# A change to a kernel

A Trainium2 kernel in raw Bass. Each change is traced through the code before it is run; then its result is given, and at the end why.

## The inputs

From the reference program:

~~~python
D_MODEL = 1024
BATCH = 1
SEQ = 256
DEPTH = 2
GRID_W = 64
CTX_LEN = 256
EPS = 1e-6
N_HEADS = 8
Q_LORA = 384
KV_LORA = 256
QK_NOPE = 64
QK_ROPE = 32
V_HEAD = 64
ROPE_BASE = 10000.0
Q_BLOCK = 128
ATTN_SCALE = (QK_NOPE + QK_ROPE) ** -0.5
HY_WIDTH = 512
HY_EMB = 17
HY_FILTER_HIDDEN = 64
HY_DECAY_MIN = -math.log(1e-2) / 1.5
HY_DECAY_MAX = -math.log(1e-2) / 0.3
D_FF = 2816
N_EXPERTS = 8
TOP_K = 2
N_DENSE = (DEPTH + 1) // 2
N_MOE = DEPTH // 2
KV_START = Q_LORA
HY_START = KV_START + KV_LORA + QK_ROPE
GATE_START = HY_START + 3 * HY_WIDTH
IN_COLS = GATE_START + 2 * D_MODEL
DEPTH_2 = 1
CHUNK = 64
LEFT_CHUNKS = 8
BAND = (LEFT_CHUNKS + 1) * CHUNK
ATT_HEADS = 8
ATT_HEAD_DIM = 64
ATT_WIDTH = ATT_HEADS * ATT_HEAD_DIM
MAX_REL = 128
LRU_WIDTH = D_MODEL
LRU_BLOCKS = 16
LRU_BLOCK = LRU_WIDTH // LRU_BLOCKS
CONV_WIDTH = 4
LRU_C = 8.0
N_SUB = 3
PROJ_SIZES = (ATT_WIDTH, ATT_WIDTH, ATT_WIDTH, LRU_WIDTH, LRU_WIDTH, D_MODEL, D_MODEL)
def setup_inputs(seed=0):
    out = dict(first_inputs(seed))
    for name, value in second_inputs(seed + 1).items():
        if name != "x":
            out[name + "_2"] = value
    return out
def setup_inputs(seed=0):
    import zlib
    import numpy as np
    out = dict(_drawn_inputs(seed))
    spreads = {}
    factors = {'ctx': 3.884,
     'norm1_g': 4.102,
     'norm2_g': 16.256,
     'q_norm_g': 8.0,
     'kv_norm_g': 8.0,
     'hy_short_b': 5.704,
     'hy_b1': 5.701,
     'hy_b2': 4.954,
     'hy_freq': 8.0,
     'hy_decay': 5.527,
     'final_g': 7.539,
     'norm_post_2': 8.615,
     'conv_b_2': 3.459,
     'lru_ba_2': 59.457,
     'lru_bx_2': 26.516}
    for name, (base, spread) in spreads.items():
        noise = np.random.default_rng([zlib.crc32(name.encode()), seed]).standard_normal(out[name].shape)
        drawn = base * np.exp(spread * noise) if base else spread * noise
        out[name] = __import__('jax').numpy.asarray(drawn.astype(out[name].dtype))
    for name, factor in factors.items():
        out[name] = (out[name] * factor).astype(out[name].dtype)
    return out
~~~

## The kernel

This version passes the check below. Parts that the changes do not touch are left out, as marked.

~~~python
import math
from contextlib import ExitStack
import numpy as np
import concourse.bass as bass
from concourse import mybir
ALU = mybir.AluOpType
ACT = mybir.ActivationFunctionType
AX = mybir.AxisListType
F32 = mybir.dt.float32
F32R = mybir.dt.float32r
U32 = mybir.dt.uint32
P = 128
D = 1024
S = 256
NC = D // P
# ... lines 16 to 19 left out
HY = 512
HYC = HY // P
# ... lines 22 to 24 left out
NE = 8
# ... lines 26 to 49 left out
CAP = P
GB = DFF // 256
PSLOTS = GB * 4 + 2 * GB
EXTRA = 2 * S // (CAP + 1)
PASSES = NE + EXTRA
# ... lines 55 to 102 left out
class Plan:
# ... lines 104 to 115 left out
    def chunk(self, name, owner, tiles=0, mod=False):
        if mod:
            self.mod_end += [self.steps + j + 1 for j in range(NC // 2)]
            self.steps += NC // 2 - 1
        t0 = self.tiles
        t1 = t0 + tiles
        for t in range(t0, t1):
            if t % TPS == TPS - 1 and t != t1 - 1:
                self.steps += 1
                self.slot_end[t // TPS] = self.steps
        self.steps += 1
        if tiles and t1 % TPS == 0:
            self.slot_end[t1 // TPS - 1] = self.steps
        self.order += [("split", s) for s in range(-(-t0 // TPS), -(-t1 // TPS))]
        self.tiles = t1
        self.rank[owner] += 1
        self.name[name] = len(self.c)
        self.c.append(dict(name=name, owner=owner, t0=t0, t1=t1, end=self.steps, rank=self.rank[owner]))
        self.complete.append(t1 // TPS)
# ... lines 135 to 165 left out
            self.c.append(dict(name=f"drained{i}", owner="D", t0=self.tiles, t1=self.tiles, end=self.steps,
                               rank=self.rank["D"]))
            self.name[f"drained{i}"] = len(self.c) - 1
            self.complete.append(self.tiles // TPS)
    def side(self):
        b = self.mods
        if b > NMODB:
            return
        self.order += [("mod", 4 * b + j) for j in range(4)] if b < NMODB else []
        if b:
            self.chunk(f"modT{b-1}", "D")
        if b < NMODB:
            self.chunk(f"mod{b}", "A", mod=True)
        self.mods = b + 1
# ... lines 180 to 184 left out
def make_plan():
# ... lines 186 to 202 left out
    for b in range(FIRST_MOD + 1):
        p.side()
        for name in FILTER_STAGES[b]:
            p.chunk(name, "D")
    for l in range(2):
        L = f"L{l}"
        p.chunk(f"{L}.n1", "D")
        if l == 0:
            for name in SPECTRA:
                p.chunk(name, "A")
        for i in range(KVC):
            p.chunk(f"{L}.kv{i}", "D", NC)
# ... lines 215 to 220 stand in the diff
            p.chunk(f"{L}.uk{i}", "A", KVC)
        for i in range(4):
# ... lines 223 to 238 stand in the diff
            p.chunk(f"{L}.ga{n}", "A", NC)
            p.chunk(f"{L}.ba{n}", "D", 4)
            p.chunk(f"{L}.gh{n}", "A", NC)
            p.chunk(f"{L}.bh{n}", "D", 4)
            p.side()
        for n in range(NC):
            p.chunk(f"{L}.o{n}", "D", NC)
        p.chunk(f"{L}.n2", "D")
# ... lines 247 to 253 left out
        else:
            for q in range(2):
                for f in range(HALF):
                    p.chunk(f"{L}.ff.{q}.g{f}", "A", NC)
                    p.chunk(f"{L}.ff.{q}.u{f}", "D", NC)
# ... lines 259 to 265 stand in the diff
    p.chunk("final", "D")
    for j in range(3):
# ... lines 268 to 270 left out
        else:
            for n in range(8):
                p.chunk(f"B.qk{n}", "A", NC)
            for t in range(2):
                p.chunk(f"B.v{t}", "A", 1 if t == 1 else 31)
# ... lines 276 to 297 left out
def build(nc, io):
# ... lines 299 to 301 left out
    with ExitStack() as ctx:
# ... lines 303 to 311 left out
        hH = sb("hH", [P, NC, 2 * S], F32R)
        early = nc.alloc_sbuf_tensor_at("early", [P, NC * 2 * S], F32, offset=early_at)
        hL = sb("hL", [P, NC, 2 * S], F32R)
        arena_at = -(-nc.sbuf_base // 32) * 32
        arena = sb("arena", [P, ARENA])
# ... lines 317 to 323 left out
        small = sb("small", [P, 104])
# ... lines 325 to 329 left out
        def view(at, n, width, dt=F32):
            v = (arena if dt is F32 else rounded)[:, at:at + n * width]
            return v.rearrange("p (n w) -> p n w", n=n)
        def C(name, a=0, b=None):
            at, w = CST[name]
            return cst[:, at + a:at + (w if b is None else b)]
# ... lines 336 to 342 left out
        pe_step = sem("pe_step")
        act_free = sem("act_free")
# ... lines 345 to 352 left out
        norm_ready = sem("norm_ready")
        nhi_ready = sem("nhi_ready")
        nlo_ready = sem("nlo_ready")
# ... lines 356 to 371 left out
        z_ready = sem("z_ready")
        Y_ready = sem("Y_ready")
        o_ready = sem("o_ready")
        hyhi_ready = sem("hyhi_ready")
        hylo_ready = sem("hylo_ready")
# ... lines 377 to 393 left out
        NORMS = ["L0.n1", "L0.nkv", "L0.nq", "L0.n2", "L1.n1", "L1.nkv", "L1.nq", "L1.n2", "final",
                 "B.pre0", "B.post0", "B.pre1", "B.post1", "B.pre2", "B.post2"]
        NORM_CHUNKS = {n: KVC if "nkv" in n else QC if "nq" in n else NC for n in NORMS}
        def norm_at(label, n=0):
# ... lines 398 to 407 stand in the diff
            return early[0:FH, at:at + n] if l else arena[0:FH, 16384 + at:16384 + at + n]
# ... lines 409 to 411 left out
        def wait_free(eng, name):
            eng.wait_ge(free_of[plan[name]["owner"]], plan[name]["rank"])
# ... lines 414 to 417 left out
        def rank_of(eng, name, q, prior=False):
# ... lines 419 to 488 left out
        def _(pe):
# ... lines 490 to 497 left out
            def lin(name, mov, T, norm=None):
                begin(name)
                c = plan[name]
                for i, t in enumerate(range(c["t0"], c["t1"])):
# ... lines 502 to 507 left out
                    if norm:
                        pe.wait_ge(nlo_ready, split_at(norm, i + 1))
# ... lines 510 to 544 left out
            def side():
                b = mods[0]
                if b > NMODB:
                    return
                if b:
                    mod_turn(b - 1)
                if b < NMODB:
                    mod_block(b)
                mods[0] += 1
# ... lines 554 to 591 left out
            def feed_forward(name, T, t0):
                L = plan.loops[name]
                for sem_, key in ((act_free, "A"), (dve_free, "D")):
# ... lines 595 to 597 left out
                with pe.Fori(0, L["times"]) as q:
                    for c in range(HCHUNKS):
# ... lines 600 to 604 left out
                        elif b < 2 * HALF and b % 2 == 0:
                            pe.wait_ge(act_free, q * HA + (L["A"] + b // 2 + 1))
# ... lines 607 to 612 left out
                        for i in range(nk):
# ... lines 614 to 616 left out
                            if c == 0:
                                pe.wait_ge(nlo_ready, split_at(f"B.pre{name[-1]}", i + 1))
# ... lines 619 to 630 left out
            def experts(hrow):
                pe.wait_ge(act_free, M["A"])
# ... lines 633 to 638 left out
                def one(q, expert):
# ... lines 640 to 709 left out
                pe.wait_ge(act_free, M["A"] + PASSES * per["A"])
                pe.wait_ge(dve_free, M["D"] + PASSES * per["D"])
            pe.wait_ge(cact_ready, 1)
            def filters(stage):
                for l in range(2):
# ... lines 715 to 741 left out
                    if stage == 4:
# ... lines 743 to 745 left out
                        for f in range(4):
                            begin(f"f{l}.K{f}")
                            o = bank(f"f{l}.K{f}")
                            src = hsum if f < 2 else hdif
# ... lines 750 to 762 left out
            for l, q0, T in LAYERS:
                L = f"L{l}"
                allk = lambda k: (hH[:, k, :], hL[:, k, :])
                qk_ = lambda k: (hH[:, k, q0:q0 + T], hL[:, k, q0:q0 + T])
# ... lines 767 to 769 left out
                for i in range(KVC):
                    lin(f"{L}.kv{i}", allk, 512, f"{L}.n1" if i == 0 else None)
# ... lines 772 to 777 stand in the diff
                cqh, cql = view(12288, QC, T, F32R), view(12288 + 1536, QC, T, F32R)
                pe.wait_ge(nlo_ready, split_at(f"{L}.nkv", KVC))
# ... lines 780 to 791 left out
                        mm = pe.matmul(o, xh, wl, start=False, stop=(k == KVC - 1))
                    step(mm)
# ... lines 794 to 799 stand in the diff
                    wait_free(pe, f"{L}.uv{i}")
# ... lines 801 to 805 left out
                for c in range(HYC):
# ... lines 807 to 824 stand in the diff
                        for t in range(2):
# ... lines 826 to 831 stand in the diff
                        for f in range(4):
# ... lines 833 to 839 stand in the diff
                for n in range(NC):
# ... lines 841 to 846 stand in the diff
                for n in range(NC):
# ... lines 848 to 859 stand in the diff
                    hrow = view(2048, 2, D)
# ... lines 861 to 870 left out
                    tri, chosen = arena[:, 14592:14720], small[:, 64:80]
# ... lines 872 to 879 left out
                else:
                    hid = lambda k: (view(FF_AT, HALF, T, F32R)[:, k, :], view(FF_AT + HALF * T, HALF, T, F32R)[:, k, :])
                    for q in range(2):
                        for f in range(HALF):
                            lin(f"{L}.ff.{q}.g{f}", qk_, T, f"{L}.n2" if q + f == 0 else None)
                            lin(f"{L}.ff.{q}.u{f}", qk_, T)
                            side()
# ... lines 887 to 893 stand in the diff
            mean_square("final", view(0, NC, S), NC, S)
            hx = lambda k: (hH[:, k, S:2 * S], hL[:, k, S:2 * S])
# ... lines 896 to 954 left out
            def ahead(name):
                if name[0:2] in ("f0", "f1"):
                    return
                c = plan.name[name]
                done = plan.complete[c - 1] if c else 0
                cap = min(x for x in caps if x >= st["s"])
                for s in range(st["s"], min(cap, max(done + SPL, -(-plan.c[c]["t1"] // TPS)))):
                    one(s)
                    st["s"] = s + 1
# ... lines 964 to 966 left out
        def x_scale(L, which, r, n):
            l = int(L[1])
            i = {(0, 0): 0, (0, 1): 2, (1, 0): 4, (1, 1): 5}[(l, which)]
            return dv[:, i + r, n:n + 1], mod_at(48 * l + 24 * which + n, r)
        @block.scalar
        def _(act):
# ... lines 973 to 976 left out
            def split_hi(s):
# ... lines 978 to 981 left out
                act.activation(whi[:, s % SPL, :], raw[:, g % RAW, :], ACT.Copy).then_inc(hi_ready, 1)
            ahead, st = splitter(split_hi)
            def evac(name, *ops):
                ahead(name)
                wait_chunk(act, name)
                for op in ops:
                    ins = op(bank(name))
                ins.then_inc(act_free, 1)
            def square(src, dst, n):
                act.activation(dst[:, n, :], src[:, n, :], ACT.Square).then_inc(sq_ready, 1)
# ... lines 992 to 995 left out
            def his(label, n_of, src, dst, shift=None, streams=1, beside=()):
                for n in range(n_of):
                    act.wait_ge(norm_ready, norm_at(label, n + 1))
                    if shift is None:
                        ins = act.activation(dst(n), src(n), ACT.Copy)
                    for r in range(streams if shift else 0):
                        c = slice(r * S, (r + 1) * S)
                        ins = act.activation(dst(n)[:, c], src(n)[:, c], ACT.Identity, bias=shift(r, n))
                    ins.then_inc(nhi_ready, 1)
                    if beside:
                        l, f = divmod(n, 4)
                        evac(beside[n], lambda o: act.activation(view(FILTER_AT[l]["E"], 4, 512)[:, f, :], o, ACT.Copy))
            def attention(l, tiles, scale, oh):
# ... lines 1009 to 1014 left out
                def exps(i):
# ... lines 1016 to 1018 left out
                    if l == "B":
                        act.activation(pb[:, i % 4, 0:nk], pb[:, i % 4, 0:nk], ACT.Exp, bias=small[:, j:j + 1],
                                       accum_out=small[:, 2 + j:3 + j]).then_inc(exp_ready, 1)
# ... lines 1022 to 1024 left out
                    act.activation(pb[:, j, 0:nk], bank(f"{l}.S{i}")[:, 0:nk], ACT.Exp, bias=small[:, j:j + 1],
                                   scale=scale, accum_out=small[:, 2 + j:3 + j]).then_inc(act_free, 1)
                exps(0)
                for i in range(n + 1):
                    if i + 1 < n:
                        exps(i + 1)
                    if i < n:
# ... lines 1032 to 1035 left out
                        act.activation(pT[:, i % 2, 0:nk], bank(f"{l}.PT{i}")[:, 0:nk], ACT.Copy).then_inc(act_free, 1)
                    if i >= 1 and (i - 1) % 2 == 1:
# ... lines 1038 to 1040 left out
                        act.activation(oh[:, hp, qt * P:(qt + 1) * P], bank(o)[:, 0:P], ACT.Copy).then_inc(ohi_ready, 1)
# ... lines 1042 to 1050 left out
            def feed_forward(name, T):
# ... lines 1052 to 1058 left out
                with act.Fori(0, L["times"]) as q:
# ... lines 1060 to 1073 left out
                    def hid_hi(f):
                        act.wait_ge(dve_free, q * HD + (L["D"] + f + 1))
                        act.activation(hid_h[:, f, :], h32[:, f % 2, :], ACT.Copy).then_inc(hidhi_ready, 1)
# ... lines 1077 to 1091 left out
            def experts():
# ... lines 1093 to 1096 left out
                def one(q, expert):
# ... lines 1098 to 1104 left out
                    def turned(b):
                        pass_chunk(act, f"HT{b}", q)
                        act.activation(hh[:, 2 * b:2 * b + 2, :], pass_bank(f"HT{b}")[:, 0:2 * P]
                                       .rearrange("p (j t) -> p j t", j=2), ACT.Copy).then_inc(hthi_ready, 1)
                    for s in range(SPL):
                        hi(s)
                    for i in range(2):
                        pass_chunk(act, f"X{i}", q)
                        act.activation(xh[:, 4 * i:4 * i + 4, :], pass_bank(f"X{i}")
                                       .rearrange("p (k t) -> p k t", k=4), ACT.Copy).then_inc(xhi_ready, 1)
                    pass_chunk(act, "S", q)
                    act.activation(arena[:, 4608:4864], pass_bank("S")[:, 0:S], ACT.Copy).then_inc(act_free, 1)
# ... lines 1117 to 1130 left out
                    act.activation(arena[:, 13568:14080], pass_bank("DA"), ACT.Copy).then_inc(act_free, 1)
                def skip(q):
                    for sem_, n, base in ((hi_ready, PSLOTS, M["slot"]), (xhi_ready, 2, 0), (act_free, per["A"], M["A"]),
# ... lines 1134 to 1144 left out
            def side():
                b = mods[0]
                if b < NMODB:
                    if b >= 2:
                        wait_chunk(act, f"modT{b-2}")
                    if st["s"]:
                        ahead(f"mod{b}")
                    wait_chunk(act, f"mod{b}")
                    act.activation(modrow[:, b % 2, :], bank(f"mod{b}"), ACT.Copy).then_inc(act_free, 1)
                mods[0] = b + 1
# ... lines 1155 to 1169 left out
            for l, q0, T in LAYERS:
# ... lines 1171 to 1176 left out
                his(f"{L}.n1", NC, lambda n: view(0, NC, 512)[:, n, :], lambda n: hH[:, n, :],
                    lambda r, n: x_scale(L, 0, r, n)[1], 2, SPECTRA if l == 0 else ())
# ... lines 1179 to 1182 left out
                    wait_free(act, f"{L}.kv{i}")
                    square(view(15360, KVC, 512), view(4096, KVC, 512), i)
# ... lines 1185 to 1190 stand in the diff
                root(f"{L}.nkv", arena[:, 6656:7168])
                root(f"{L}.nq", arena[:, 7168:7168 + T])
                his(f"{L}.nkv", KVC, lambda n: view(15360, KVC, 512)[:, n, :],
                    lambda n: view(10240, KVC, 512, F32R)[:, n, :])
                his(f"{L}.nq", QC, lambda n: view(8192, QC, T)[:, n, :],
                    lambda n: view(12288, QC, T, F32R)[:, n, :])
                kT = view(0, NH, 512)
                for i in range(4):
                    evac(f"{L}.uk{i}",
                         lambda o: act.activation(kT[0:64, 2 * i, :], o[0:64, :], ACT.Copy),
                         lambda o: act.activation(kT[0:64, 2 * i + 1, :], o[64:128, :], ACT.Copy))
                act.wait_ge(nlo_ready, split_at(f"{L}.nq", QC))
                for i in range(4):
# ... lines 1204 to 1221 stand in the diff
                act.wait_ge(m_ready, l + 1)
                act.activation(hH[:, :, q0:q0 + T], view(4096, NC, T), ACT.Copy).then_inc(mhi_ready, 1)
                for n in range(NC):
                    ahead(f"{L}.o{n}")
                    if n:
                        wait_free(act, f"{L}.o{n-1}")
                        square(xs[:, :, q0:q0 + T], view(0, NC, T), n - 1)
                    wait_chunk(act, f"{L}.o{n}")
                ahead(f"{L}.n2")
# ... lines 1231 to 1238 stand in the diff
                    act.activation(small[:, 20:22], small[:, 16:18], ACT.Sigmoid, scale=-1.0).then_inc(gates_ready, 1)
                    experts()
                else:
# ... lines 1242 to 1244 left out
                    def hid_hi(q, f):
                        wait_free(act, f"{L}.ff.{q}.u{f}")
                        act.activation(hid_h[:, f, :], h32[:, f % 2, :], ACT.Copy).then_inc(hidhi_ready, 1)
                    for q in range(2):
                        for f in range(HALF):
                            if f >= 2:
                                wait_free(act, f"{L}.ff.{q}.u{f-2}")
                            evac(f"{L}.ff.{q}.g{f}", lambda o: act.activation(sg[:, f % 2, :], o[:, 0:T], ACT.Silu))
# ... lines 1253 to 1255 left out
                            side()
                        hid_hi(q, HALF - 1)
                        for n in range(NC):
                            ahead(f"{L}.ff.{q}.d{n}")
                            if q and n:
# ... lines 1261 to 1267 stand in the diff
                    ahead("L1.n1")
                    wait_free(act, f"L0.ff.1.d{NC-1}")
                    square(xs, view(0, NC, 512), NC - 1)
            act.wait_ge(dve_free, M["D"] + PASSES * per["D"])
            for n in range(NC):
                square(xs[:, :, S:2 * S], view(0, NC, S), n)
            root("final", arena[:, 4096:4096 + S])
            for j in range(3):
                for n in range(NC):
                    act.wait_ge(norm_ready, norm_at("final" if j == 0 else f"B.post{j-1}", n + 1))
# ... lines 1278 to 1286 left out
                else:
# ... lines 1288 to 1309 left out
                    act.activation(view(2048, NC, S, F32R), view(11264, NC, S), ACT.Copy).then_inc(lru_a, 1)
# ... lines 1311 to 1313 left out
                    act.activation(hH[:, :, S:2 * S], view(13312, NC, S), ACT.Copy).then_inc(mhi_ready, 1)
# ... lines 1315 to 1325 left out
        def _(dve):
            chain = [0]
            def link(ins):
                chain[0] += 1
                ins.then_inc(d_link, 1)
                dve.wait_ge(d_link, chain[0])
# ... lines 1332 to 1336 left out
            def evac(name, *ops):
                ahead(name)
                wait_chunk(dve, name)
                for i, op in enumerate(ops):
                    ins = op(bank(name))
                    if i < len(ops) - 1:
                        link(ins)
                ins.then_inc(dve_free, 1)
# ... lines 1345 to 1349 left out
            def normalise(label, T, rst, n_of, src, gain, shift, h32, lo, hi, full=False):
                dve.wait_ge(std_ready, NORMS.index(label) + 1)
                link(dve.reciprocal(rst, rst))
                streams = 1 if shift is None else T // S
                added = shift is not None and full
                def low(n):
                    dve.wait_ge(nhi_ready, split_at(label, n + 1))
# ... lines 1357 to 1363 left out
                    ins.then_inc(nlo_ready, 1)
                for n in range(n_of):
# ... lines 1366 to 1375 left out
                    ins.then_inc(norm_ready, 1)
# ... lines 1377 to 1380 left out
            def rope(name, T, at, dst, head, rest):
# ... lines 1382 to 1390 left out
                dve.tensor_tensor(tb, o[96:128, 0:T], C("sin")[96:128, w], ALU.mult).then_inc(dve_free, 1)
                wait_free(dve, name)
                dve.tensor_tensor(dst[64:96, head, :], ta, tb, ALU.add).then_inc(rope_ready, 1)
# ... lines 1394 to 1471 left out
            def feed_forward(name, T, gate, acc, streams):
# ... lines 1473 to 1477 left out
                def turn(q):
# ... lines 1479 to 1484 left out
                    def mul(f):
                        c = plan.c[L["chunk"] + 2 * f + 1]
                        dve.wait_ge(act_free, q * HA + (L["A"] + f + 1))
# ... lines 1488 to 1516 left out
            def route(hf):
                lg, top = small[:, 24:32], small[:, 32:40]
                cmb, chosen, before = small[:, 40:56], small[:, 64:80], small[:, 80:96]
# ... lines 1520 to 1531 left out
                for t in range(2):
                    i0, i1 = small[:, 12 + 2 * t:13 + 2 * t], small[:, 13 + 2 * t:14 + 2 * t]
                    dve.tensor_scalar(lg, C("iota"), i0, None, ALU.is_equal)
                    link(dve.tensor_scalar(top, C("iota"), i1, None, ALU.is_equal))
                    link(dve.tensor_tensor(chosen[:, 8 * t:8 * t + 8], lg, top, ALU.add))
                    link(dve.tensor_scalar(lg, lg, small[:, 18 + t:19 + t], None, ALU.mult))
                    link(dve.scalar_tensor_tensor(out=cmb[:, 8 * t:8 * t + 8], in0=top, scalar=small[:, 20 + t:21 + t],
                                                  in1=lg, op0=ALU.mult, op1=ALU.add))
                dve.tensor_copy(small[:, 22:23], small[:, 21:22]).then_inc(comb_ready, 1)
                hrow = arena[:, 2048:4096].rearrange("p (i w) -> p i w", i=4)
                for i in range(4):
                    evac(f"hr{i}", lambda o: dve.tensor_copy(hrow[:, i, :], o))
                cnt = small[:, 24:32]
                evac("pos", lambda o: dve.tensor_copy(before, o[:, 0:16]), lambda o: dve.tensor_copy(cnt, o[:, 16:24]))
                wait_free(dve, "pos")
                link(dve.scalar_tensor_tensor(out=before, in0=before, scalar=1.0, in1=chosen, op0=ALU.add, op1=ALU.mult))
                p3 = ptab[:, 0:NE, :].rearrange("p e t -> p t e")
                w3 = wtab[:, 0:NE, :].rearrange("p e t -> p t e")
# ... lines 1550 to 1575 stand in the diff
                hh, hl = view(7936, 2 * GB, P, F32R), view(10752, 2 * GB, P, F32R)
                sel, selw = view(4096, 2, P), view(4352, 2, P)
# ... lines 1578 to 1580 left out
                def one(q, expert):
# ... lines 1582 to 1635 left out
            def side():
                b = mods[0] - 1
                if 0 <= b < NMODB:
                    if st["s"]:
                        ahead(f"modT{b}")
                    wait_chunk(dve, f"modT{b}")
                    o = bank(f"modT{b}").rearrange("p (q j r) -> p q r j", q=4, j=4)
                    dve.tensor_reduce(modT[:, 4 * b:4 * b + 4, :], o[:, :, 0:3, :], AX.X, ALU.add).then_inc(dve_free, 1)
                mods[0] += 1
# ... lines 1645 to 1720 left out
            for l, q0, T in LAYERS:
                L = f"L{l}"
                hf = view(0, NC, 512)
                norm(f"{L}.n1", D, 512, early[:, 3584:4096] if l == 0 else arena[:, 4096:4608], NC, lambda n: xs[:, n, :],
                     lambda r, n: x_scale(L, 0, r, n)[0], lambda r, n: x_scale(L, 0, r, n)[1],
                     lambda n: hf[:, n, :], lambda n: hL[:, n, :], lambda n: hH[:, n, :])
                pkv, pq = view(15360, KVC, 512), view(8192, QC, T)
                for i in range(KVC):
                    evac(f"{L}.kv{i}", lambda o: dve.tensor_copy(pkv[:, i, :], o))
# ... lines 1730 to 1732 left out
                for h in range(1, NH):
                    ins = dve.tensor_copy(kT[64:96, h, :], kT[64:96, 0, :])
# ... lines 1735 to 1740 stand in the diff
                variance(f"{L}.nq", Q_LORA, T, rq)
                normalise(f"{L}.nkv", 512, rkv, KVC, lambda n: pkv[:, n, :], lambda r, n: Vv(f"kvn{l}", n, n + 1), None,
# ... lines 1743 to 1748 left out
                    ahead(f"{L}.uk{i}")
                for i in range(4):
# ... lines 1751 to 1756 stand in the diff
                zT, x0 = view(0, HYC, T), view(2048, HYC, T)
                U = view(16384, 2, T)
                for c in range(HYC):
                    for v in range(3):
                        dst = x0[:, c, :] if v == 2 else U[:, v, :]
                        d3 = dst.rearrange("p (s t) -> p s t", t=S)
# ... lines 1763 to 1766 left out
                        evac(f"{L}.hy{c}{v}",
                             lambda o: dve.tensor_scalar(dst, o[:, 0:T], w[1], bb, ALU.mult, ALU.add),
# ... lines 1769 to 1772 left out
                        if v == 1:
                            wait_free(dve, f"{L}.hy{c}1")
                            ins = dve.tensor_tensor(zT[:, c, :], U[:, 0, :], U[:, 1, :], ALU.mult)
                            if c == HYC - 1:
                                ins.then_inc(z_ready, 1)
                            else:
                                link(ins)
# ... lines 1780 to 1792 stand in the diff
                    dve.tensor_tensor(Y[:, 2:4, :], Z[:, 0:2, :], KF[:, 2:4, :], ALU.mult)
                    link(dve.tensor_tensor(Y[:, 0:2, :], Z[:, 0:2, :], KF[:, 0:2, :], ALU.mult))
                    link(dve.tensor_tensor(Z[:, 0:2, :], Z[:, 2:4, :], KF[:, 0:2, :], ALU.mult))
                    for t in range(2):
                        dve.scalar_tensor_tensor(out=Y[:, t, :], in0=T1[:, t, :], scalar=C("negm", t, t + 1),
                                                 in1=Y[:, t, :], op0=ALU.mult, op1=ALU.add)
# ... lines 1799 to 1805 stand in the diff
                        evac(f"{L}.y{s}{c}", lambda o: dve.scalar_tensor_tensor(
                            out=tmp[:, 1, :], in0=o[:, 0:S], scalar=small[:, FILTER_NORM[l] + c:FILTER_NORM[l] + c + 1], in1=tmp[:, 0, :],
                            op0=ALU.mult, op1=ALU.add))
                        wait_free(dve, f"{L}.y{s}{c}")
                        ins = dve.tensor_tensor(o32[:, c, :], tmp[:, 1, :], xc, ALU.mult)
                        if c == HYC - 1:
# ... lines 1812 to 1815 left out
                    dve.tensor_tensor(view(2048, HYC, T, F32R)[:, :, s * S:(s + 1) * S], o32,
                                      view(0, HYC, T, F32R)[:, :, s * S:(s + 1) * S].bitcast(F32), ALU.subtract)\
                        .then_inc(hylo_ready, 1)
                    dve.wait_ge(hylo_ready, u + 1)
# ... lines 1820 to 1828 left out
                for n in range(NC):
# ... lines 1830 to 1832 left out
                    for s in range(T // S):
                        r = 1 if l == 1 else s
                        xv = xs[:, n, q0 + s * S:q0 + (s + 1) * S]
# ... lines 1836 to 1838 left out
                    ins.then_inc(dve_free, 1)
# ... lines 1840 to 1846 stand in the diff
                    continue
                sg = view(FF_AT + 2 * HALF * T, 2, T)
                h32 = view(FF_AT + 2 * HALF * T + 2 * T, 2, T)
                for q in range(2):
                    for f in range(HALF):
# ... lines 1852 to 1855 left out
                        evac(f"{L}.ff.{q}.u{f}",
                             lambda o: dve.tensor_tensor(h32[:, f % 2, :], sg[:, f % 2, :], o[:, 0:T], ALU.mult))
                        side()
                    for n in range(NC):
                        ahead(f"{L}.ff.{q}.d{n}")
                        wait_chunk(dve, f"{L}.ff.{q}.d{n}")
                        for s in range(2):
                            xv = xs[:, n, s * S:(s + 1) * S]
# ... lines 1864 to 1870 stand in the diff
                late_modulation()
                softplus()
                wait_free(dve, f"{L}.ff.1.d{NC-1}")
            dve.wait_ge(dve_free, M["D"] + PASSES * per["D"])
            xl = lambda n: xs[:, n, S:2 * S]
            norm("final", D, S, arena[:, 4096:4096 + S], NC, xl, lambda r, n: Vv("fg", n, n + 1), None, xl, None, None)
            fh = view(0, NC, S)
            for j in range(3):
                norm(f"B.pre{j}", D, S, arena[:, 4096:4096 + S], NC, xl, lambda r, n: dv[:, 7 + j, n:n + 1],
                     lambda r, n: mod_at(96 + 24 * j + n, 2), lambda n: fh[:, n, :], lambda n: hL[:, n, S:2 * S],
                     lambda n: hH[:, n, S:2 * S])
                if j != 1:
                    dve.wait_ge(nlo_ready, split_at(f"B.pre{j}", NC))
                    link(dve.memset(fh, 0.0))
                    feed_forward(f"B.ff{j}", S, lambda r, n: 1.0, lambda n: fh[:, n, :], 1)
                else:
# ... lines 1887 to 1904 left out
                    dve.tensor_copy(small[:, 91:92], small[:, 8:9]).then_inc(lru_d, 1)
# ... lines 1906 to 1944 left out
                dve.wait_ge(std_ready, NORMS.index(f"B.post{j}") + 1)
                link(dve.reciprocal(rst, rst))
                for n in range(NC):
                    link(dve.scalar_tensor_tensor(out=t32[:, n, :], in0=fh[:, n, :], scalar=dv[:, 10 + j, n:n + 1],
                                                  in1=rst, op0=ALU.mult, op1=ALU.mult))
                    dve.tensor_tensor(xl(n), xl(n), t32[:, n, :], ALU.add).then_inc(norm_ready, 1)
            dve.wait_ge(norm_ready, norm_at("B.post2", NC))
            dve.tensor_copy(small[:, 92:93], small[:, 8:9]).then_inc(out_ready, 1)
        @block.gpsimd
        def _(pool):
# ... lines 1955 to 1973 left out
            wait_free(pool, f"L1.bh{NC-1}")
# ... lines 1975 to 2151 left out
~~~

## The check

Each version is built for the chip and then run in the instruction-level simulator with its race detector on. The run must end, and the outputs must be finite and agree with the reference within bounds. A version can fail by a data race, a semaphore race, a deadlock, NaN or inf, wrong values, a read of memory that it has not written, or a refusal by the build. The simulator fills memory that was never written with NaN and refuses most reads of bytes that still belong to an earlier tile. The race detector takes semaphore waits and drains, with what follows from them, as order. Queue order serves between TensorE's matmuls and transposes, except in the row-tile case below; on another engine it does not order a compute instruction's write after an earlier compute instruction's read, whatever the distance. It also counts as data races, when nothing orders them, two engines on one PSUM bank and 32-partition quadrant, reads included; two matmuls from different row tiles of one tiling mode into one bank and quadrant; and two Pool instructions in which different Q7 cores both read or both write the same 16 partitions, the cores being counted from each operand's start partition. A wait on an engine's compute instruction covers its earlier compute instructions. Most reads of SBUF or PSUM bytes last written under another tensor's name are refused, padding included.

## Change 1, to the kernel above

~~~diff
--- before.py
+++ after.py
@@ -215,6 +215,8 @@
         p.chunk(f"{L}.kr", "D", NC)
         for i in range(QC):
             p.chunk(f"{L}.q{i}", "D", NC)
+            if l == 0:
+                p.side()
         p.chunk(f"{L}.nkv", "D")
         p.chunk(f"{L}.nq", "D")
         for i in range(4):
@@ -223,16 +225,21 @@
             p.chunk(f"{L}.uv{i}", "A", 2 * 4 if i == 3 else 0)
         for h in range(NH):
             p.chunk(f"{L}.uq{h}", "D", QC)
+            if l == 0 and h % 2:
+                p.side()
         attn(L, 4 if l == 0 else 2)
         for c in range(HYC):
             for v in range(3):
                 p.chunk(f"{L}.hy{c}{v}", "D", NC)
             p.side()
-        for s in range(2 if l == 0 else 1):
-            for t in range(2):
-                p.chunk(f"{L}.z{s}{t}", "D")
+        streams = range(2 if l == 0 else 1)
+        for s in streams:
+            p.chunk(f"{L}.z{s}0", "A")
+            p.chunk(f"{L}.z{s}1", "D")
+        for s in streams:
             for f in range(4):
-                p.chunk(f"{L}.Z{s}{f}", "D")
+                p.chunk(f"{L}.Z{s}{f}", "A")
+        for s in streams:
             for c in range(HYC):
                 p.chunk(f"{L}.y{s}{c}", "D")
         for n in range(NC):
@@ -259,7 +266,7 @@
                     p.side()
                 for n in range(NC):
                     p.chunk(f"{L}.ff.{q}.d{n}", "D", HALF)
-                    if n % 2:
+                    if q and n % 2:
                         p.side()
             while p.mods <= NMODB:
                 p.side()
@@ -398,10 +405,11 @@
             return sum(NORM_CHUNKS[m] for m in NORMS[:NORMS.index(label)]) + n
         def sq_at(label, n):
             return norm_at(label, n)
-        SPLIT = [n for n in NORMS if n != "final" and "post" not in n]
+        SPLIT = [n for n in NORMS if n not in ("final", "L1.n2") and "post" not in n]
         def split_at(label, n=0):
             return sum(NORM_CHUNKS[m] for m in SPLIT[:SPLIT.index(label)]) + n
         ATTN = {"L0": 0, "L1": 32, "B": 48}
+        ZROW = (8192, 16384)
         LAYERS = ((0, 0, 2 * S), (1, S, S))
         spectra = nc.dram_tensor("spectra", (2, P, 4 * HY), F32, kind="Internal").ap()
         def filter_work(l, at, n):
@@ -772,6 +780,8 @@
                 lin(f"{L}.kr", allk, 512)
                 for i in range(QC):
                     lin(f"{L}.q{i}", qk_, T)
+                    if l == 0:
+                        side()
                 mean_square(f"{L}.nkv", view(4096, KVC, 512), KVC, 512)
                 mean_square(f"{L}.nq", view(5120, QC, T), QC, T)
                 ckvh, ckvl = view(10240, KVC, 512, F32R), view(11264, KVC, 512, F32R)
@@ -794,6 +804,8 @@
                 pe.wait_ge(nlo_ready, split_at(f"{L}.nq", QC))
                 for h in range(NH):
                     lin(f"{L}.uq{h}", lambda k: (cqh[:, k, :], cql[:, k, :]), T)
+                    if l == 0 and h % 2:
+                        side()
                 kT, qT = view(0, NH, 512), view(4096, NH, T)
                 pe.wait_ge(rope_ready, (l + 1) * (NH + 1))
                 for i in range(4):
@@ -807,18 +819,20 @@
                     for v in range(3):
                         lin(f"{L}.hy{c}{v}", qk_, T)
                     side()
-                zT, zrow, Z, Y = view(0, HYC, T), view(8192, 2, 512), view(14336, 4, 512), view(4096, 4, 512)
+                zT, Z, Y = view(0, HYC, T), view(14336, 4, 512), view(4096, 4, 512)
                 Fm = C("F").rearrange("p (t f) -> p t f", t=2)
                 G = C("G").rearrange("p (f t) -> p f t", f=4)
+                pe.wait_ge(z_ready, l + 1)
                 for s in range(T // S):
-                    u = (0 if l == 0 else 2) + s
-                    pe.wait_ge(z_ready, l + 1)
                     for t in range(2):
                         begin(f"{L}.z{s}{t}")
                         for c in range(HYC):
                             mm = pe.transpose(bank(f"{L}.z{s}{t}")[:, c * P:(c + 1) * P],
                                               zT[:, c, s * S + t * P:s * S + (t + 1) * P], ident)
                         step(mm)
+                for s in range(T // S):
+                    zrow = view(ZROW[s], 2, 512)
+                    wait_free(pe, f"{L}.z{s}0")
                     wait_free(pe, f"{L}.z{s}1")
                     for f in range(4):
                         begin(f"{L}.Z{s}{f}")
@@ -826,6 +840,8 @@
                             mm = pe.matmul(bank(f"{L}.Z{s}{f}"), Fm[:, t, f * P:(f + 1) * P], zrow[:, t, :],
                                            start=(t == 0), stop=(t == 1))
                         step(mm)
+                for s in range(T // S):
+                    u = (0 if l == 0 else 2) + s
                     pe.wait_ge(Y_ready, u + 1)
                     for c in range(HYC):
                         begin(f"{L}.y{s}{c}")
@@ -833,7 +849,6 @@
                             mm = pe.matmul(bank(f"{L}.y{s}{c}")[:, 0:S], Y[:, f, c * P:(c + 1) * P], G[:, f, :],
                                            start=(f == 0), stop=(f == 3))
                         step(mm)
-                pe.wait_ge(hylo_ready, (2, 3)[l])
                 oh, ol = view(10240, 4, T, F32R), view(12288, 4, T, F32R)
                 yh, yl = view(0, 4, T, F32R), view(2048, 4, T, F32R)
                 wait_free(pe, f"{L}.O{len(attention_order(L, T // P)) // 2 - 1}")
@@ -841,6 +856,7 @@
                     lin(f"{L}.ga{n}", qk_, T)
                     lin(f"{L}.ba{n}", lambda k: (oh[:, k, :], ol[:, k, :]), T)
                     lin(f"{L}.gh{n}", qk_, T)
+                    pe.wait_ge(hylo_ready, (2, 3)[l])
                     lin(f"{L}.bh{n}", lambda k: (yh[:, k, :], yl[:, k, :]), T)
                     side()
                 pe.wait_ge(mlo_ready, l + 1)
@@ -848,12 +864,12 @@
                     lin(f"{L}.o{n}", qk_, T)
                 mean_square(f"{L}.n2", view(0, NC, T), NC, T)
                 if l == 1:
-                    pe.wait_ge(nlo_ready, split_at("L1.n2", NC))
                     h32 = view(0, NC, S)
                     router = Vv("router").rearrange("p (k e) -> p k e", k=NC)
                     for t in range(2):
                         begin(f"route{t}")
                         for k in range(NC):
+                            pe.wait_ge(norm_ready, norm_at("L1.n2", k + 1))
                             mm = pe.matmul(bank(f"route{t}")[:, 0:NE], h32[:, k, t * P:(t + 1) * P], router[:, k, :],
                                            start=(k == 0), stop=(k == NC - 1))
                         step(mm)
@@ -887,7 +903,7 @@
                         pe.wait_ge(hidlo_ready, HALF * (q + 1))
                         for n in range(NC):
                             lin(f"{L}.ff.{q}.d{n}", hid, T)
-                            if n % 2:
+                            if q and n % 2:
                                 side()
                     while mods[0] <= NMODB:
                         side()
@@ -1185,6 +1201,8 @@
                 ahead(f"{L}.kr")
                 for i in range(QC):
                     ahead(f"{L}.q{i}")
+                    if l == 0:
+                        side()
                 for i in range(QC):
                     wait_free(act, f"{L}.q{i}")
                     square(view(8192, QC, T), view(5120, QC, T), i)
@@ -1204,18 +1222,27 @@
                     evac(f"{L}.uv{i}", lambda o: act.activation(view(8192, 4, 512)[:, i, :], o, ACT.Copy))
                 for h in range(NH):
                     ahead(f"{L}.uq{h}")
+                    if l == 0 and h % 2:
+                        side()
                 attention(L, T // P, SCALE, view(10240, 4, T, F32R))
                 for c in range(HYC):
                     for v in range(3):
                         ahead(f"{L}.hy{c}{v}")
                         wait_chunk(act, f"{L}.hy{c}{v}")
                     side()
-                ahead(f"{L}.z00")
+                for s in range(T // S):
+                    evac(f"{L}.z{s}0", lambda o: act.activation(view(ZROW[s], 2, 512)[:, 0, :], o, ACT.Copy))
+                for s in range(T // S):
+                    if s:
+                        act.wait_ge(Y_ready, 1)
+                    for f in range(4):
+                        evac(f"{L}.Z{s}{f}", lambda o: act.activation(view(14336, 4, 512)[:, f, :], o, ACT.Copy))
                 for s in range(T // S):
                     u = (0 if l == 0 else 2) + s
                     act.wait_ge(o_ready, u + 1)
                     act.activation(view(0, HYC, T, F32R)[:, :, s * S:(s + 1) * S], view(9216, HYC, S), ACT.Copy)\
                        .then_inc(hyhi_ready, 1)
+                act.wait_ge(hylo_ready, (2, 3)[l])
                 for n in range(NC):
                     merge(L, n, T, view(8192, 2, T), view(9216, 2, T))
                     side()
@@ -1231,8 +1258,9 @@
                 wait_free(act, f"{L}.o{NC-1}")
                 square(xs[:, :, q0:q0 + T], view(0, NC, T), NC - 1)
                 root(f"{L}.n2", arena[:, 4096:4096 + T])
-                his(f"{L}.n2", NC, lambda n: view(0, NC, T)[:, n, :], lambda n: hH[:, n, q0:q0 + T],
-                    (lambda r, n: x_scale(L, 1, r, n)[1]) if l == 0 else None, 2)
+                if l == 0:
+                    his(f"{L}.n2", NC, lambda n: view(0, NC, T)[:, n, :], lambda n: hH[:, n, q0:q0 + T],
+                        lambda r, n: x_scale(L, 1, r, n)[1], 2)
                 if l == 1:
                     act.wait_ge(comb_ready, 1)
                     act.activation(small[:, 18:20], small[:, 16:18], ACT.Sigmoid)
@@ -1261,7 +1289,7 @@
                                 wait_free(act, f"{L}.ff.1.d{n-1}")
                                 square(xs, view(0, NC, 512), n - 1)
                             wait_chunk(act, f"{L}.ff.{q}.d{n}")
-                            if n % 2:
+                            if q and n % 2:
                                 side()
                     while mods[0] <= NMODB:
                         side()
@@ -1550,26 +1578,34 @@
                 b3, c3 = (v.rearrange("p (t e) -> p t e", t=2) for v in (before, cmb))
                 dve.tensor_scalar(p3, b3, -1.0, None, ALU.add)
                 link(dve.tensor_copy(w3, c3))
-                over, upto, one = cnt, small[:, 32:40], small[:, 56:64]
+                over, upto = cnt, small[:, 32:40]
                 link(dve.tensor_scalar(over, cnt, float(CAP), None, ALU.is_gt))
                 link(dve.tensor_tensor_scan(upto, ones[:, 0:NE], over, 0.0, ALU.mult, ALU.add))
                 link(dve.tensor_tensor(upto, upto, over, ALU.subtract))
                 for j in range(EXTRA):
-                    link(dve.tensor_scalar(one, upto, float(j), None, ALU.is_equal))
-                    link(dve.tensor_tensor(one, one, over, ALU.mult))
-                    link(dve.tensor_reduce(etab[:, 4 + j:5 + j], one, AX.X, ALU.add))
+                    one = picks[:, 8 * j:8 * j + 8]
+                    ins = dve.scalar_tensor_tensor(out=one, in0=upto, scalar=float(j), in1=over, op0=ALU.is_equal,
+                                                   op1=ALU.mult)
+                link(ins)
+                for j in range(EXTRA):
+                    one = picks[:, 8 * j:8 * j + 8]
+                    dve.tensor_tensor(picked[:, j, 0, :], one, C("iota"), ALU.mult)
                     for t in range(2):
-                        for src, dst, off in ((before, ptab, -1.0 - CAP), (cmb, wtab, 0.0)):
-                            link(dve.tensor_tensor(top8, src[:, 8 * t:8 * t + 8], one, ALU.mult))
-                            link(dve.tensor_reduce(dst[:, NE + j, t:t + 1], top8, AX.X, ALU.add))
-                            link(dve.tensor_scalar(dst[:, NE + j, t:t + 1], dst[:, NE + j, t:t + 1], off, None,
-                                                   ALU.add))
-                    link(dve.tensor_tensor(one, one, C("iota"), ALU.mult))
-                    link(dve.tensor_reduce(etab[:, j:j + 1], one, AX.X, ALU.add))
+                        dve.tensor_tensor(picked[:, j, 1 + t, :], before[:, 8 * t:8 * t + 8], one, ALU.mult)
+                        ins = dve.tensor_tensor(picked[:, j, 3 + t, :], cmb[:, 8 * t:8 * t + 8], one, ALU.mult)
+                link(ins)
+                for j in range(EXTRA):
+                    dve.tensor_reduce(etab[:, 4 + j:5 + j], picks[:, 8 * j:8 * j + 8], AX.X, ALU.add)
+                    dve.tensor_reduce(etab[:, j:j + 1], picked[:, j, 0:1, :], AX.X, ALU.add)
+                    dve.tensor_reduce(ptab[:, NE + j, :], picked[:, j, 1:3, :], AX.X, ALU.add)
+                    ins = dve.tensor_reduce(wtab[:, NE + j, :], picked[:, j, 3:5, :], AX.X, ALU.add)
+                link(ins)
+                link(dve.tensor_scalar(ptab[:, NE:PASSES, :], ptab[:, NE:PASSES, :], -1.0 - CAP, None, ALU.add))
                 dve.tensor_copy(passes_i[0:1, :], etab[0:1, :]).then_inc(table_ready, 1)
             ptab = arena[:, 14848:14848 + 2 * PASSES].rearrange("p (q t) -> p q t", t=2)
             wtab = arena[:, 14912:14912 + 2 * PASSES].rearrange("p (q t) -> p q t", t=2)
-            etab, top8 = arena[:, 14976:14984], arena[:, 14984:14992]
+            etab, picks = arena[:, 14976:14984], arena[:, 14984:14984 + 8 * EXTRA]
+            picked = arena[:, 15104:15104 + 40 * EXTRA].rearrange("p (j v e) -> p j v e", v=5, e=NE)
             def experts():
                 xh, xlo = view(4864, NC, P, F32R), view(5888, NC, P, F32R)
                 sg, hid32 = view(6912, 2, 256), view(7424, 2, 256)
@@ -1735,6 +1771,8 @@
                 link(ins)
                 for i in range(QC):
                     evac(f"{L}.q{i}", lambda o: dve.tensor_copy(pq[:, i, :], o[:, 0:T]))
+                    if l == 0:
+                        side()
                 rkv, rq = arena[:, 6656:7168], arena[:, 7168:7168 + T]
                 dve.wait_ge(spec_out, 32)
                 variance(f"{L}.nkv", KV_LORA, 512, rkv)
@@ -1751,6 +1789,8 @@
                     ahead(f"{L}.uv{i}")
                 for h in range(NH):
                     rope(f"{L}.uq{h}", T, for_l + 2 + h, qT, h, True)
+                    if l == 0 and h % 2:
+                        side()
                 oh, ol = view(10240, 4, T, F32R), view(12288, 4, T, F32R)
                 attention(L, T // P, SCALE, oh, ol)
                 KF = view(6144, 4, 512)
@@ -1780,13 +1820,11 @@
                     side()
                 dve.wait_ge(z_ready, l + 1)
                 wait_free(dve, f"{L}.hy{HYC-1}2")
-                zrow, Z, Y, T1 = view(8192, 2, 512), view(14336, 4, 512), view(4096, 4, 512), view(9216, 2, 512)
+                Z, Y, T1 = view(14336, 4, 512), view(4096, 4, 512), view(9216, 2, 512)
+                for s in range(T // S):
+                    evac(f"{L}.z{s}1", lambda o: dve.tensor_copy(view(ZROW[s], 2, 512)[:, 1, :], o))
                 for s in range(T // S):
                     u = (0 if l == 0 else 2) + s
-                    for t in range(2):
-                        evac(f"{L}.z{s}{t}", lambda o: dve.tensor_copy(zrow[:, t, :], o))
-                    for f in range(4):
-                        evac(f"{L}.Z{s}{f}", lambda o: dve.tensor_copy(Z[:, f, :], o))
                     wait_free(dve, f"{L}.Z{s}3")
                     dve.wait_ge(spec_in, 16 * (l + 1))
                     dve.tensor_tensor(T1, Z[:, 2:4, :], KF[:, 2:4, :], ALU.mult)
@@ -1799,7 +1837,7 @@
                     link(dve.tensor_tensor(Y[:, 2:4, :], Y[:, 2:4, :], Z[:, 0:2, :], ALU.add))
                     dve.tensor_copy(Y[0:1, 2, :], T1[0:1, 0, :]).then_inc(Y_ready, 1)
                     dve.wait_ge(Y_ready, u + 1)
-                    o32, tmp = view(9216, HYC, S), view(14336, 2, S)
+                    o32, tmp = view(9216, HYC, S), view(8192, 2, S)
                     for c in range(HYC):
                         zc, xc = zT[:, c, s * S:(s + 1) * S], x0[:, c, s * S:(s + 1) * S]
                         link(dve.tensor_scalar(tmp[:, 0, :], zc, Vv(f"hb{l}", c, c + 1), None, ALU.mult))
@@ -1840,7 +1878,8 @@
                 hf = view(0, NC, T)
                 norm(f"{L}.n2", D, T, arena[:, 4096:4096 + T], NC, lambda n: xs[:, n, q0:q0 + T],
                      lambda r, n: x_scale(L, 1, r + l, n)[0], lambda r, n: x_scale(L, 1, r + l, n)[1],
-                     lambda n: hf[:, n, :], lambda n: hL[:, n, q0:q0 + T], lambda n: hH[:, n, q0:q0 + T], l == 1)
+                     lambda n: hf[:, n, :], None if l else lambda n: hL[:, n, q0:q0 + T],
+                     None if l else lambda n: hH[:, n, q0:q0 + T], l == 1)
                 if l == 1:
                     route(hf)
                     experts()
@@ -1864,7 +1903,7 @@
                             ins = dve.scalar_tensor_tensor(out=xv, in0=bank(f"{L}.ff.{q}.d{n}")[:, s * S:(s + 1) * S],
                                                            scalar=mod_at(40 + n, s), in1=xv, op0=ALU.mult, op1=ALU.add)
                         ins.then_inc(dve_free, 1)
-                        if n % 2:
+                        if q and n % 2:
                             side()
                 while mods[0] <= NMODB:
                     side()
~~~

### Trace

1. The hunks, in order.
- Plan: `p.side()` after each `L0.q{i}` (3) and after each odd `L0.uq{h}` (4).
- Plan: z0 and Z move to owner A; order becomes all z, all Z, all y.
- `L0.ff.0.d` loses 4 sides.
- `SPLIT` loses `L1.n2`; `ZROW = (8192, 16384)` is new.
- PE: matching sides; z/Z/y loops split; `hylo_ready` wait moves to before `bh{n}`; the router waits on `norm_ready`.
- ACT: matching sides; evacuates z0 and Z; waits `Y_ready` 1 and `hylo_ready`; `his` for n2 runs only when l == 0.
- DVE: `route` batched through `picks` and `picked`; sides; z1 evacuation only; `tmp` at 8192; `L1.n2` gets lo and hi of None.

2. Sides. L0.q: plan, PE, ACT and DVE each call side after q0, q1, q2. L0.uq: all four call after h = 1, 3, 5, 7. ff d: all four use `if q and n % 2`. Seven are added and four removed, so modulation arrives earlier; `while p.mods <= NMODB` takes any remainder. `side()` returns past NMODB in the plan and on PE, and ACT and DVE test the block number. `mod_at(40 + n, s)` needs blocks 10 and 11, which move no later: before the ff d loop the net change is +7, after it +3.

3. Do denser sides starve the weight ring? `order` puts 4 mod entries per side among the split slots, and `raw[:, g % RAW, :]` indexes a ring. Eight tiles per slot fit `PSLOTS = GB * 4 + 2 * GB`. Taking kv as slots 0-1, kr 2, q 3-5, uk 6, uv 7, uq spans slots 8-10 and the order is 8, M1, 9, M2, 10, M3, M4, 11.
`ahead` reaches `done + SPL` slots. At uq0, done is 8. SPL = 3 reaches slot 10, past M1 and M2; PE can finish M1 without a new ACT evacuation, so M2 and slot 10 need 5 resident entries. SPL = 4 would reach slot 11, with M2, 10, M3, M4, 11 making 14. Values of SPL, RAW and `caps`, and the loader, are left out. This stays an unproven deadlock risk.

4. Z path addresses for L0 (T = 512, words): zT 0-2048, x0 2048-4096, Y 4096-6144, KF 6144-8192, zrow0 8192-9216, T1 and o32 9216-10240, oh and ol 10240-14336, Z 14336-16384, zrow1 and U 16384-17408. Does zrow1 overwrite a live U? U is last read by `zT[:, c, :], U[:, 0, :], U[:, 1, :]` at c = 3, carrying `z_ready`. PE waits `z_ready, l + 1` before z00; ACT writes after PE's z10, DVE after its own `z_ready` wait. v = 2 writes x0, not U. Closed. U already reaches 17408, so the bounds hold.

5. zrow0 covers attention's value rows at 8192. Both writers wait for PE's later z chunk, which follows PE's attention reads. PE waits both `z{s}0` (ACT) and `z{s}1` (DVE) before Z matmuls. Every half is written before its read.

6. Z written by ACT. First trip: `evac("L0.Z00")` waits for the PE chunk, which waited on DVE's z01, itself after DVE's attention work. Second stream: `act.wait_ge(Y_ready, 1)`. The increment sits on DVE's final Y copy, after DVE's reads and writes of Z, and covers earlier DVE instructions. DVE reads under `wait_free(dve, "L0.Z13")`, now `act_free` through the owner lookup. For L1 there is one stream and no wait is needed. Closed.

7. Is there a cycle? PE issues Z00-Z03, Z10-Z13, then y. If Z10 waits for a bank, ACT must free it: Z0 evacuations wait only on PE, and Z1 evacuations wait on `Y_ready` 1, which DVE raises after Z03 and before needing y00. After that ACT waits `o_ready` 1, which needs y0 only. PE's `Y_ready` 2 needs DVE's s = 1, which needs Z13 and stream 0's hyhi. ACT evacuates Z13 before hyhi, so the chain advances.

8. `tmp` at 8192-8704 overwrites zrow0 after `wait_free(dve, "L0.Z03")`, so PE has finished reading it. Moving off 14336 matters, since ACT fills Z for stream 1 at that moment. Stream 1's T1 overwrites o32, read by ACT's hyhi copy; DVE's hylo subtract consumes that copy's result, so the order exists before stream 1. Its wait line is left out but that block is unchanged.

9. The `hylo_ready` move. ACT's `merge` writes 8192-10240, over tmp and o32. PE now runs ga earlier, so its old protection is gone; `act.wait_ge(hylo_ready, (2, 3)[l])` before merge replaces it. PE waits the same count before reading yh and yl in bh; hylo follows hyhi. Totals: 2 after L0, 3 after L1. Closed.

10. L1.n2. `his` no longer counts 8 on `nhi_ready`, DVE's low part no longer counts 8 on `nlo_ready`, and `SPLIT` drops both. Could `split_at("L1.n2")` raise? The printed uses are `low(n)`, the removed PE wait and L0's lin. `final` is also outside SPLIT and passes None, None, so normalise has that path. Is h32 complete at `norm_ready`? The old `his` copied h32 without shift right after that same wait, so the full shift was already present. PE waits k + 1 per chunk, then t = 1 repeats satisfied waits. Does anyone need L1.n2's hH or hL? The printed experts take gathered rows through xh; the router uses h32. Hidden expert lines are unchanged.

11. Route. EXTRA = 512 // 129 = 3, PASSES = 11. ptab 14848-14870, wtab 14912-14934, etab 14976-14984, picks 14984-15008, picked 15104-15224: disjoint among themselves and from tri at 14592-14720. Earlier Z data there was finished before DVE's L1 spectral work ended. Other owners of 15104-15224 during routing are not printed.

12. Route arithmetic and order. `(upto == j) * over` matches the old pair. picked rows 0; 1, 2; 3, 4 are all written for each j before reduction. `picked[:, j, 1:3, :]` reduces [P, 2, 8] to [P, 2] for ptab, rows 3:5 for wtab. The offset -1 - CAP is then added once to passes 8 to 10; wtab's old offset was 0. The Trainium skill's Vector engine page says a same-engine read after write needs a semaphore; each batch ends in `link(ins)`, whose wait covers earlier writes. The scan, in-place add and etab copy all follow links. All operands start on partition 0. etab columns 3 and 7 are unwritten by route both before and after.

13. New PSUM reads are legal: ACT and DVE copy fp32 into SBUF. z0 and z1 are separate chunks, with PE waiting on both owners.

14. Weighing. No printed line yields a race, wrong value or unwritten read. The riskiest access is ACT's refill of Z for stream 1, closed by `act.wait_ge(Y_ready, 1)`. The remaining doubts are a ring deadlock from dense sides (step 3), on hidden constants, and the hidden use of 15104-15224. The forecast is a pass.

Verdict before the run: it passes the check (chance of passing: 70 in 100).

### Result

The version passed the check.

## Why change 1 passed

A near version failed with a data race:

~~~text
RaceCondition: Single-core race (core 0)
WRITE(arena) without proper synchronization with prior op READ(arena) which is DVE instruction #413, but this WRITE is only synchronized with DVE instructions through #412.
Prior Instruction I-17809 : DVE TensorTensor wait:S[hyhi_ready]>=2 out=[dt.float32r@rounded_50_set+2304:[[17408, 128], [512, 4], [1, 256]]] in=[dt.float32@arena_set+9216:[[17408, 128], [1, 1024]], dt.float32@rounded_50_set+256:[[17408, 128], [512, 4], [1, 256]]] op=AluOpType.subtract  update:S[hylo_ready]++1
[cut]
~~~

From that version to this one:

~~~diff
--- before.py
+++ after.py
@@ -1243,4 +1243,5 @@
                     act.activation(view(0, HYC, T, F32R)[:, :, s * S:(s + 1) * S], view(9216, HYC, S), ACT.Copy)\
                        .then_inc(hyhi_ready, 1)
+                act.wait_ge(hylo_ready, (2, 3)[l])
                 for n in range(NC):
                     merge(L, n, T, view(8192, 2, T), view(9216, 2, T))
~~~

The easiest place to break is the reuse of `view(9216, ...)` by `merge`. The change moves PE's `pe.wait_ge(hylo_ready, (2, 3)[l])` from before the ga chunks to just before `bh{n}`, so a finished ga chunk no longer implies that DVE has finished with `o32`. ACT then calls `merge(L, n, T, view(8192, 2, T), view(9216, 2, T))`; for L0 the second view is words 9216 to 10240, the same 1024 words as `o32`. The added `act.wait_ge(hylo_ready, (2, 3)[l])` restores the order, because the subtract that reads `o32` carries that increment.

The near version lacks only that line. Its message names the subtract I-17809: input at arena 9216, 1024 words, output at 2304 = 2048 + 256, waiting `hyhi_ready` 2 and raising `hylo_ready`, so it is L0's second stream. The write was ordered only through DVE #412, one short of #413. The cut message does not name the writer; it is likely ACT's first merge write there.

The rule comes from the message and the check: a write on another engine needs a wait that covers the earlier read. In the earlier kernel PE's wait before ga, followed by ACT's use of ga, likely gave that order.

On a chip. No chip run of this version is shown, and a pass in the simulator leaves that open.

The trace in hindsight. The forecast was right. Step 9 decided it: it saw that PE running ga earlier removed the old protection, named merge over 8192 to 10240 and `o32`, and named the replacing ACT wait; the near run confirms that. Step 14 ranked the Z refill as riskiest, while the failure shown is the one that step 9 closes. The pass settles, for the simulator, the ring deadlock left open in step 3, which rested on left-out SPL, RAW, `caps` and loader lines, and the other users of 15104 to 15224 in step 11. Step 8 rested on a left-out hyhi wait; the message shows it on the subtract as `hyhi_ready` at least 2. Step 10 rested partly on hidden expert lines.

To carry over. When a change moves a semaphore wait later on one engine, list the other engines that were ordered only through work behind that wait, and check that each one overwriting the guarded buffer is still ordered after the last reader, by a wait or drain or what follows from them.
